# A change to a kernel

A Trainium2 kernel in raw Bass. Each change is traced through the code before it is run; then its result is given, and at the end why.

## The inputs

From the reference program:

~~~python
D_MODEL = 1024
BATCH = 1
SEQ = 128
DEPTH = 2
DEC_BATCH = 1
DEC_SEQ = 1024
PAST_LEN = 128
GRID_W = 64
N_MIXERS = 2
N_HYENA = (DEPTH + 1) // 2
N_SSD = DEPTH // 2
RMS_EPS = 1e-6
HY_SHORT_W = 3
HY_EMB = 33
HY_BANDS = (HY_EMB - 1) // 2
HY_HIDDEN = 64
HY_SHORT_DECAY_FRAC = 0.3
HY_LONG_DECAY_FRAC = 1.5
HY_DECAY_TARGET = 1e-2
HY_MAX_DECAY = math.log(HY_DECAY_TARGET) / HY_SHORT_DECAY_FRAC
HY_MIN_DECAY = math.log(HY_DECAY_TARGET) / HY_LONG_DECAY_FRAC
SSD_D_INNER = 2 * D_MODEL
SSD_HEAD_DIM = 64
SSD_HEADS = SSD_D_INNER // SSD_HEAD_DIM
SSD_GROUPS = 4
SSD_STATE = 128
SSD_CONV_W = 5
SSD_CHUNK = 128
SSD_XBC = SSD_D_INNER + 2 * SSD_GROUPS * SSD_STATE
SSD_IN = SSD_D_INNER + SSD_XBC + 2 * SSD_HEADS
N_EXPERTS = 16
EXPERT_FF = 1024
EC_FACTOR = 2
kernel_name = 'hybrid_hyena_ssd_expert_choice_dit_step'
~~~

The reference program's inputs, by name, type and shape:

~~~text
x_prompt: float32 [1, 128, 1024]
x_sample: float32 [1, 1024, 1024]
state_ssd: float32 [1, 1, 2, 32, 64, 128]
c: float32 [1, 1024]
c_ctx: float32 [1024]
norm_g: float32 [2, 2, 1024]
ada_w: float32 [2, 1024, 6144]
ada_b: float32 [2, 6144]
hy_in_w: float32 [1, 1024, 3072]
hy_in_b: float32 [1, 3072]
hy_short_w: float32 [1, 3, 3072]
hy_short_b: float32 [1, 3072]
hy_f_w1: float32 [1, 33, 64]
hy_f_b1: float32 [1, 64]
hy_f_w2: float32 [1, 64, 64]
hy_f_b2: float32 [1, 64]
hy_f_w3: float32 [1, 64, 2048]
hy_f_freq: float32 [1, 64]
hy_f_bias: float32 [1, 1024]
hy_out_w: float32 [1, 1024, 1024]
ssd_in_w: float32 [1, 1024, 5184]
ssd_conv_w: float32 [1, 5, 3072]
ssd_conv_b: float32 [1, 3072]
ssd_dt_bias: float32 [1, 2, 32]
ssd_A_log: float32 [1, 2, 32]
ssd_D: float32 [1, 32]
ssd_norm_g: float32 [1, 2048]
ssd_out_w: float32 [1, 2048, 1024]
moe_router: float32 [2, 1024, 16]
moe_w_gate: float32 [2, 16, 1024, 1024]
moe_w_up: float32 [2, 16, 1024, 1024]
moe_w_down: float32 [2, 16, 1024, 1024]
final_norm_g: float32 [1024]
~~~

## The kernel

This version passes the check below. Parts that the changes do not touch are left out, as marked.

~~~python
from contextlib import ExitStack
import numpy as np
import concourse.bass as bass
from concourse import mybir
F32 = mybir.dt.float32
F32R = mybir.dt.float32r
U32 = mybir.dt.uint32
ALU = mybir.AluOpType
ACT = mybir.ActivationFunctionType
AX = mybir.AxisListType
P = 128
D = 1024
KD = D // P
TILES = 9
# ... lines 15 to 20 left out
HALF = 512
# ... lines 22 to 37 left out
V_G1, V_A2, V_B2, V_G2 = range(4)
# ... lines 39 to 63 left out
    def sb(self, name, shape, dt=F32):
        return self.ctx.enter_context(self.nc.sbuf_tensor(self.prefix + name, shape, dt))
    def psum(self, name="banks"):
        return self.ctx.enter_context(self.nc.psum_tensor(self.prefix + name, [P, 8, HALF], F32))
    def sem(self, name):
        sem = self.nc.alloc_semaphore(name=self.prefix + name)
        self.sems.append(sem)
        return sem
ADA_SLOTS = 4
ADA_K = KD // ADA_SLOTS
# ... lines 74 to 82 stand in the diff
        self.ada = io["ada_w"].rearrange("l (u k p) n -> p l u k n", p=P, u=ADA_SLOTS)
    def load_ahead(self, sp, n):
        at, half = n * HALF, ADA_SLOTS // 2
        for v in range(2):
            us = slice(v * half, (v + 1) * half)
            sp.dma_start(self.ahead[:, n - 1, us, :, :], self.ada[:, 0, us, :, at:at + HALF]).then_inc(self.s_ahead[n - 1][v], 16)
    def load(self, sp, n):
        layer, at = EARLY_PIECES[n] // 12, EARLY_PIECES[n] % 12 * HALF
        for u in range(ADA_SLOTS):
            if n:
                sp.wait_ge(self.s_acc, (ADA_SLOTS * (n - 1) if n > FRONT_PIECES else 0) + u + 1)
            sp.dma_start(self.ring[:, u, :, :], self.ada[:, layer, u, :, at:at + HALF]).then_inc(self.s_in[u], 16)
    def product(self, pe, n, out):
        ahead = 1 <= n < FRONT_PIECES
        ring = self.ahead[:, n - 1, :, :, :] if ahead else self.ring
        for u in range(ADA_SLOTS):
            if not ahead:
                pe.wait_ge(self.s_in[u], 16 * (n - FRONT_PIECES + 2 if n else 1))
            elif u % 2 == 0:
                pe.wait_ge(self.s_ahead[n - 1][u // 2], 16)
            for k in range(ADA_K):
                for j in range(4):
                    ins = pe.matmul(out[32 * j:32 * j + 32, :], self.keep["cond_t"][:, u * ADA_K + k, :],
                                    ring[:, u, k, j * P:(j + 1) * P],
                                    start=(u == 0 and k == 0), stop=(u == ADA_SLOTS - 1 and k == ADA_K - 1))
            ins.then_inc(self.s_acc, 1)
    def finished(self, eng, n):
        eng.wait_ge(self.s_acc, ADA_SLOTS * (n + 1))
class LatePieces:
    def __init__(self, m, io, keep, pairs, room):
        self.io, self.keep, self.pairs, self.room = io, keep, pairs, room
        self.count = 2 * len(pairs)
        self.rows = m.sb("late_rows", [P, self.count, P])
        self.bias = m.sb("late_bias", [P, self.count, P])
        self.s_zero = m.sem("late_bias_zero")
        self.s_bias = m.sem("late_bias_in")
        self.s_in = [m.sem(f"late_piece_in{i}") for i in range(self.count)]
# ... lines 120 to 123 left out
    def load_bias(self, eng):
        eng.wait_ge(self.s_zero, 1)
        for i, (n, _) in enumerate(self.pairs):
            for c in range(2):
                eng.dma_start(self.bias[c::32, 2 * i:2 * i + 2, :], row_blocks(self.io["ada_b"][n // 12])[:, n % 12:n % 12 + 2, :]
                              ).then_inc(self.s_bias, 16)
    def load(self, eng):
        ada = self.io["ada_w"].rearrange("l (u k p) n -> p l u k n", p=P, u=ADA_SLOTS)
        for i in range(self.count):
            n = self.pairs[i // 2][0] + i % 2
            for v in range(2):
                us = slice(v * ADA_SLOTS // 2, (v + 1) * ADA_SLOTS // 2)
                eng.dma_start(self.room[:, i, us, :, :], ada[:, n // 12, us, :, n % 12 * HALF:(n % 12 + 1) * HALF]
                              ).then_inc(self.s_in[i], 16)
    def product(self, pe, i, out):
        pe.wait_ge(self.s_in[i], 32)
        for u in range(ADA_SLOTS):
            for k in range(ADA_K):
                for j in range(4):
                    ins = pe.matmul(out[32 * j:32 * j + 32, :], self.keep["cond_t"][:, u * ADA_K + k, :],
                                    self.room[:, i, u, k, j * P:(j + 1) * P],
                                    start=(u == 0 and k == 0), stop=(u == ADA_SLOTS - 1 and k == ADA_K - 1))
        ins.then_inc(self.s_acc, 1)
    def keep_rows(self, act, banks):
        act.wait_ge(self.s_acc, self.count)
        act.activation(self.rows[:, :, :], banks, ACT.Copy).then_inc(self.s_row, 1)
    def clear_bias(self, pool):
        pool.memset(self.bias[:, :, :], 0.0).then_inc(self.s_zero, 1)
    def add_bias(self, pool):
        pool.wait_ge(self.s_row, 1)
        pool.wait_ge(self.s_bias, 32 * len(self.pairs))
        pool.tensor_tensor(self.rows[:, :, :], self.rows[:, :, :], self.bias[:, :, :], ALU.add).then_inc(self.s_sum, 1)
    def store(self, eng):
        eng.wait_ge(self.s_sum, 1)
        for i, (n, which) in enumerate(self.pairs):
            for c in range(2):
                eng.dma_start(row_blocks(self.io["vec_dram"][n // 12, c, which]), self.rows[c::32, 2 * i:2 * i + 2, :]
                              ).then_inc(self.s_out, 16)
        eng.wait_ge(self.s_out, 32 * len(self.pairs))
def row_blocks(a):
    return a.rearrange("(n j w) -> j n w", j=4, w=P)
def phase_front(nc, io, keep):
    mod = keep["modulation"]
    rows = mod.rows
    with ExitStack() as ctx:
        m = Mem(nc, ctx, "front_")
        RING = 3
# ... lines 171 to 175 left out
        HF = 3
# ... lines 177 to 181 left out
        xr, pos, xn, junk = work[:, 0:RING, :], work[:, 3:5, :], work[:, 5:7, :], work[:, 7, :]
        hf = m.sb("h", [P, HF, KD, P])
        st = m.sb("stats", [P, 2, 3])
        pb = keep["first_banks"]
# ... lines 186 to 206 left out
        s_ea = m.sem("evicted_act")
        s_ed = m.sem("evicted_dve")
# ... lines 209 to 217 left out
        PARAM_BANK, MOD_BANK = 7, 4
# ... lines 219 to 226 left out
        with nc.Block() as block:
            @block.sync
            def _(sp):
                sp.dma_start(cond_rows[0:8, :], io["c_ctx"].rearrange("(k p) -> k p", p=P)).then_inc(s_c, 16)
                sp.dma_start(cond_rows[8:16, :], io["c"][0].rearrange("(k p) -> k p", p=P)).then_inc(s_c, 16)
                filt.load(sp)
                mod.load(sp, 0)
                for n in range(1, FRONT_PIECES):
                    mod.load_ahead(sp, n)
                for t in range(TILES):
# ... lines 237 to 239 left out
                    sp.dma_start(xr[:, b, :], src(t)).then_inc(s_x[b], 16)
# ... lines 241 to 247 left out
                mod.load(sp, FRONT_PIECES)
# ... lines 249 to 258 left out
            def _(act):
                def tile_stats(t):
# ... lines 261 to 268 left out
                    act.activation(junk, xr[:, t % RING, :], ACT.Square, accum_out=st[:, b, 0:1]).then_inc(s_sq, 1)
# ... lines 270 to 272 left out
                def tile_evict(t):
# ... lines 274 to 276 left out
                    if t >= HF:
                        act.wait_ge(s_lo, t - HF + 1)
                    for k in range(0, ACT_K):
                        gain, shift = args(t, k)
                        act.activation(hf[:, t % HF, k, :], turned_x(k),
                                       ACT.Identity, bias=shift, scale=gain).then_inc(s_ea, 1)
                def tile_lead(t):
                    if t == 0:
                        act.wait_ge(filt.s_mm, 2)
                    act.wait_ge(s_ea, ACT_K * (t + 1))
                    act.wait_ge(s_ed, (KD - ACT_K) * (t + 1))
                    act.activation(h_hi[:, :, t * P:(t + 1) * P], hf[:, t % HF, :, :], ACT.Copy).then_inc(s_hi, 1)
# ... lines 289 to 311 left out
            def _(pe):
# ... lines 313 to 322 left out
                mod.product(pe, 0, pb[:, PIECE_BANK[0], 0:P])
# ... lines 324 to 328 left out
                mod.product(pe, 1, pb[:, PIECE_BANK[1], 0:P])
                for n in range(2, FRONT_PIECES):
                    pe.wait_ge(s_row, n - 1)
                    mod.product(pe, n, pb[:, PIECE_BANK[n], 0:P])
                pe.wait_ge(s_row, FRONT_PIECES)
                for n in range(FRONT_PIECES):
# ... lines 335 to 338 left out
                for t in range(TILES):
                    pe.wait_ge(s_xn, t + 1)
                    if t:
                        pe.wait_ge(s_ea, ACT_K * t)
                        pe.wait_ge(s_ed, (KD - ACT_K) * t)
# ... lines 344 to 351 left out
            def _(dve):
# ... lines 353 to 360 left out
                def tile_position(t):
                    b = t % RING
                    if 0 < t < TILES:
                        dve.wait_ge(s_x[b], 16 * (t // RING + 1))
                        dve.wait_ge(s_pos[t % 2], 16 * ((t + 1) // 2))
                        dve.tensor_tensor(xr[:, b, :], xr[:, b, :], pos[:, t % 2, :], ALU.add).then_inc(s_add, 1)
                def tile_scale(t):
# ... lines 368 to 373 left out
                    dve.tensor_scalar(xn[:, b, :], xr[:, t % RING, :], st[:, b, 2:3], None, ALU.mult).then_inc(s_xn, 1)
                def tile_evict(t):
                    dve.wait_ge(s_xt, t + 1)
                    if t >= HF:
                        dve.wait_ge(s_lo, t - HF + 1)
                    for k in range(ACT_K, KD):
                        gain, shift = args(t, k)
                        dve.tensor_scalar(hf[:, t % HF, k, :], turned_x(k),
                                          gain, shift, ALU.mult, ALU.add).then_inc(s_ed, 1)
                def tile_rest(t):
                    dve.wait_ge(s_hi, t + 1)
                    dve.tensor_tensor(h_lo[:, :, t * P:(t + 1) * P], hf[:, t % HF, :, :],
# ... lines 386 to 401 left out
                turned = pb[:, MOD_BANK, :].rearrange("p (n j w) -> p n j w", n=FRONT_PIECES, j=4)
                for c in range(2):
                    modulation_columns(dve, keep, 0, c, slice(0, KD), turned[:, 0:2, :, c], turned[:, 2:4, :, c], s_gain)
# ... lines 405 to 428 left out
def phase_norm(nc, io, keep, layer):
    x_rows = io["x_dram"].rearrange("(t p) d -> t p d", p=P)
    with ExitStack() as ctx:
        m = Mem(nc, ctx, f"norm{layer}_")
        RING = 4
        xr = m.sb("x", [P, RING, D])
        xn = m.sb("xn", [P, 2, D])
        junk = m.sb("junk", [P, D])
        HF = 3
# ... lines 438 to 444 stand in the diff
        st = m.sb("stats", [P, 2, 3])
        pb = keep["ssd_banks"]
        s_x = [m.sem(f"x_in{b}") for b in range(RING)]
        s_warm = m.sem("root_table_in")
        s_sq = m.sem("squared")
        s_rt = m.sem("root")
        s_rc = m.sem("reciprocal")
        s_xn = m.sem("scaled")
        s_tr = m.sem("transposed")
        s_ea = m.sem("evicted_act")
        s_ed = m.sem("evicted_dve")
# ... lines 456 to 461 stand in the diff
        with nc.Block() as block:
            @block.sync
            def _(sp):
                for t in range(TILES):
                    b = t % RING
                    if t >= RING:
                        sp.wait_ge(s_xn, t - RING + 1)
                    sp.dma_start(xr[:, b, :], x_rows[t]).then_inc(s_x[b], 16)
                    if t == LOADS_BEHIND:
                        ssd_first(sp, io, keep)
            @block.scalar
            def _(act):
                def tile_stats(t):
# ... lines 475 to 478 left out
                    if t >= 2:
                        act.wait_ge(s_rc, t - 1)
                    act.activation(junk[:, :], xr[:, t % RING, :], ACT.Square, accum_out=st[:, b, 0:1]).then_inc(s_sq, 1)
                    act.wait_ge(s_sq, t + 1)
                    act.activation(st[:, b, 1:2], st[:, b, 0:1], ACT.Sqrt, bias=keep["eps"][:, 0:1], scale=1.0 / D
                                   ).then_inc(s_rt, 1)
                def tile_evict(t):
                    act.wait_ge(s_tr, t + 1)
                    if t >= HF:
# ... lines 488 to 494 stand in the diff
                    act.wait_ge(s_ed, 4 * t + 4)
                    act.activation(h_hi[:, :, t * P:(t + 1) * P], hf[:, t % HF, :, :], ACT.Copy).then_inc(s_hi, 1)
                act.activation(junk[:, 0:1], keep["eps"][:, 0:1], ACT.Sqrt).then_inc(s_warm, 1)
                act.wait_ge(s_warm, 1)
                tile_stats(0)
                for t in range(TILES + 2):
                    if t + 1 < TILES:
                        tile_stats(t + 1)
                    if 1 <= t <= TILES:
# ... lines 504 to 506 left out
                    if t == DT_SPLIT_AT:
                        act.wait_ge(keep["s_ssd_wdt"], 48)
                        act.activation(dt_split[:, 0, :, :], wdt[:, :, :], ACT.Copy).then_inc(s_dts, 1)
                    if t == SPLIT_AT:
# ... lines 511 to 513 left out
            def _(pe):
                def project(q, piece, ks):
                    if q is None:
                        pe.wait_ge(s_dts, 2)
                    else:
                        pe.wait_ge(s_wl, q + 1)
                    pe.wait_ge(s_lo, 3 * piece + 3)
                    out = (lambda piece: pb[0:2 * HEADS, 3 + piece, 0:THIRD]) if q is None else (
                        lambda piece: pb[:, piece, 0:THIRD])
                    parts = [dt_split[:, part, :, :] if q is None else split[:, 0, part, :, :] for part in range(2)]
# ... lines 524 to 534 stand in the diff
                        for q, piece, ks in THIRDS_BEHIND[t]:
                            project(q, piece, ks)
            @block.vector
            def _(dve):
                def tile_scale(t):
                    b = t % 2
                    dve.wait_ge(s_rt, t + 1)
                    dve.reciprocal(st[:, b, 2:3], st[:, b, 1:2]).then_inc(s_rc, 1)
                    dve.wait_ge(s_rc, t + 1)
                    if t >= 2:
                        dve.wait_ge(s_tr, t - 1)
                    dve.tensor_scalar(xn[:, b, :], xr[:, t % RING, :], st[:, b, 2:3], None, ALU.mult).then_inc(s_xn, 1)
                def tile_evict(t):
                    dve.wait_ge(s_tr, t + 1)
                    if t >= HF:
# ... lines 550 to 556 stand in the diff
                    dve.tensor_tensor(h_lo[:, :, t * P:(t + 1) * P], hf[:, t % HF, :, :],
                                      h_hi[:, :, t * P:(t + 1) * P].bitcast(F32), ALU.subtract).then_inc(s_lo, 1)
                for t in range(TILES + 3):
                    if t < TILES:
                        tile_scale(t)
                    if t >= 3:
                        tile_rest(t - 3)
                    if 1 <= t <= TILES:
                        tile_evict(t - 1)
                    if t == DT_SPLIT_AT + 1:
# ... lines 567 to 569 left out
                    if t == SPLIT_AT + 1:
# ... lines 571 to 578 left out
def phase_hyena_in(nc, io, keep):
    mod = keep["modulation"]
    rows = mod.rows
    with ExitStack() as ctx:
# ... lines 583 to 592 left out
        pb = keep["first_banks"]
# ... lines 594 to 602 left out
        s_ur = m.sem("u_rows_ready")
        s_x0 = [m.sem(f"x0_stored{b}") for b in range(2)]
        s_us = [m.sem(f"u_stored{b}") for b in range(2)]
        s_row = m.sem("piece_in_rows")
        s_gin = m.sem("gains_in")
        s_ar = m.sem("a_rows_ready")
        s_gain = m.sem("gain_columns_ready")
        s_vec = m.sem("vectors_stored")
        prm = keep["prm"]
# ... lines 612 to 618 stand in the diff
        def store_x0(eng, blk, stored):
            eng.dma_start(x0_dram[blk], out[:, 2, :]).then_inc(stored, 16)
        def store_u(eng, blk, stored):
            eng.dma_start(u_dram[:, :, blk * P:(blk + 1) * P], u_rows[:, blk % 2, :, :]).then_inc(stored, 16)
        def piece_out(q):
            return pb[:, bank(q), THIRD:HALF]
        def turned_out(q):
            return pb[:, bank(q) + 1, THIRD:HALF]
        def turned_piece(q):
            n = q - 2 - FIRST_1
            return n if 0 <= n < FRONT_PIECES else None
        with nc.Block() as block:
            @block.sync
            def _(sp):
                for layer in range(2):
                    for c in range(2):
                        sp.dma_start(rows[c::32, 2 * layer:2 * layer + 2, :], row_blocks(io["norm_g"][layer, 1])).then_inc(s_gin, 16)
                def vectors(layer):
# ... lines 637 to 643 stand in the diff
                for q in range(HY_TILES):
                    if q + 3 < HY_TILES:
                        sp.wait_ge(s_lo, q + 1)
                        hyena_weights(sp, io, keep, q + 3)
                    if q + 1 < LAST:
                        mod.load(sp, q + 1 + FRONT_PIECES)
                    if q == FIRST_1 + 1:
                        vectors(0)
                    if q == LAST + 1:
# ... lines 653 to 659 stand in the diff
                store_u(sp, LAST_BLOCK, keep["s_last_stored"])
            @block.tensor
            def _(pe):
                def project(q):
                    pe.wait_ge(s_lo, q + 1)
                    if q >= 2:
                        pe.wait_ge(s_ev, q - 1)
                        pe.wait_ge(s_row, min(q - 1, LAST))
                    product3(pe, lambda piece: pb[:, bank(q) + piece, 0:THIRD],
# ... lines 669 to 685 left out
                for q in range(HY_TILES):
                    project(q)
                    turn_piece(q)
                    if q < LAST:
                        mod.product(pe, q + FRONT_PIECES, piece_out(q))
# ... lines 691 to 745 left out
            def _(dve):
# ... lines 747 to 750 left out
                def piece(q):
                    n = q + FRONT_PIECES
                    mod.finished(dve, n)
                    turned = turned_piece(q)
                    if turned is not None:
                        ks = slice(4 * (turned % 2), 4 * (turned % 2) + 4)
                        cols = turned_out(q).rearrange("p (n j w) -> p n j w", n=1, j=4)
                        for c in range(2):
                            modulation_columns(dve, keep, 1, c, ks, cols[:, :, :, c] if turned < 2 else None,
                                               cols[:, :, :, c] if turned >= 2 else None, s_gain)
                    at = EARLY_PIECES[n]
# ... lines 762 to 816 left out
class Filter:
    PIECES = 3
    WIDTH = FOLD // PIECES
    def __init__(self, nc, m, io, filt, prm, columns, later, mod):
        self.io, self.filt, self.col = io, filt, columns
        self.bias, self.freq = [prm[:, 3, F_ROW + n:F_ROW + n + 1] for n in range(2)], prm[:, 3, F_ROW + 2:F_ROW + 3]
        with ExitStack() as until_lead:
            self.z, arg, turns = [until_lead.enter_context(nc.sbuf_tensor("filter_" + name, shape, F32)) for name, shape in
                                  (("clock", [HY_EMB, TAPS]), ("angle", [P, FOLD]), ("turns", [P, FOLD]))]
            mod.ahead = until_lead.enter_context(nc.sbuf_tensor("pieces_ahead", [P, FRONT_PIECES - 1, ADA_SLOTS, ADA_K, HALF], F32))
# ... lines 827 to 837 left out
    def load(self, eng):
        io, s_in = self.io, self.s_in
        eng.dma_start(self.z[:, :], io["zfeat"]).then_inc(s_in, 16)
        eng.dma_start(self.w1[:, :], io["hy_f_w1"][0]).then_inc(s_in, 16)
        for half in range(2):
            at = slice(half * HY_HID, (half + 1) * HY_HID)
            eng.dma_start(self.w2[at, :], io["hy_f_w2"][0]).then_inc(s_in, 16)
# ... lines 845 to 917 left out
def phase_long_conv(nc, io, keep):
    with ExitStack() as ctx:
# ... lines 920 to 941 left out
        pb = m.psum()
# ... lines 943 to 969 left out
        def fwd(which, group, part, half, c):
            wide = 256 if group < 2 else 768
            at = GROUP_AT[group] + (which * 2 + c) * wide + (part * 128 if group < 2 else part * 256 + half * 128)
            return rates[:, at:at + P]
        with nc.Block() as block:
# ... lines 975 to 1005 left out
            def _(pe):
# ... lines 1007 to 1014 left out
                def transform(order, leading, trailing, ctx_parts, ready, counter, free, h):
                    for at, blk in enumerate(order):
# ... lines 1017 to 1019 left out
                        for part in (RE, IM):
# ... lines 1021 to 1024 left out
                            else:
                                group, half = 2 + (blk - 2) // 2, blk % 2
                                own, other = (0, 1) if part == RE else (1, 0)
                                for which, table in ((own, 0), (other, 1 + part)):
                                    src = 2 * (group - 1) + which
# ... lines 1030 to 1033 left out
                        for which in range(2):
                            for part, table, lead, _ in terms:
                                pe.matmul(pb[:, lo + part, :], fwd(which, *table), lead, start=part not in seen, stop=False)
# ... lines 1037 to 1300 left out
class Router:
    COLS = 32
    BATCHES = ((0, 5), (5, TILES))
    def __init__(self, m, io, keep, layer, pb, turn_bank, part_bank, small_bank):
        self.io, self.keep, self.layer = io, keep, layer
        self.turned = pb[:, turn_bank:turn_bank + 2, :]
# ... lines 1307 to 1324 left out
        self.s_vec = m.sem("vectors_in")
# ... lines 1326 to 1328 left out
        self.s_h = m.sem("h_ready")
# ... lines 1330 to 1341 left out
    def load(self, sp):
        io, layer = self.io, self.layer
        sp.wait_ge(self.s_pad, 1)
        sp.dma_start(self.wr[:, :, 0:EXPERTS], io["moe_router"][layer].rearrange("(k p) e -> p k e", p=P)).then_inc(self.s_wr, 16)
        for c in range(2):
            for n, which in enumerate((V_A2, V_B2)):
                sp.dma_start(self.vec[:, c, n, :], io["vec_dram"][layer, c, which:which + 1, :].partition_broadcast(P)
                             ).then_inc(self.s_vec, 16)
    def store(self, pool, t):
        pool.wait_ge(self.s_h, t + 1)
        pool.dma_start(self.h_rows[t], self.hr[:, t % 2, :]).then_inc(self.s_hs[t % 2], 16)
# ... lines 1353 to 1355 left out
    def stats(self, act, t, x):
# ... lines 1357 to 1359 left out
        if t >= 2:
            act.wait_ge(self.s_h, t - 1)
# ... lines 1362 to 1365 left out
    def keep_turned(self, act, t):
# ... lines 1367 to 1369 left out
        act.activation(self.ht[:, :, :].rearrange("p (a k) c -> p a (k c)", a=2), self.turned, ACT.Copy).then_inc(self.s_ht, 1)
# ... lines 1371 to 1379 left out
    def turn(self, pe, t):
        pe.wait_ge(self.s_h, t + 1)
        if t:
            pe.wait_ge(self.s_ht, t)
        for k in range(KD):
            ins = pe.transpose(self.turned[:, k // 4, (k % 4) * P:(k % 4 + 1) * P], self.hr[:, t % 2, k * P:(k + 1) * P],
# ... lines 1386 to 1422 left out
    def rows(self, dve, ch, t, x):
        b, c = t % 2, CTX if t == 0 else LATENT
        st, hr, vec = self.st, self.hr, self.vec
        if t == 0:
            dve.wait_ge(self.s_vec, 64)
# ... lines 1428 to 1433 left out
        dve.tensor_tensor(hr[:, b, :], hr[:, b, :], vec[:, c, 1, :], ALU.add).then_inc(self.s_h, 1)
# ... lines 1435 to 1454 left out
def phase_hyena_out(nc, io, keep):
    x_rows = io["x_dram"].rearrange("(t p) d -> t p d", p=P)
    with ExitStack() as ctx:
# ... lines 1458 to 1464 left out
        xr = m.sb("x", [P, 3, D])
        t1 = m.sb("t1", [P, 2, D])
        pos = m.sb("pos", [P, 2, D])
        pb = m.psum()
        router = Router(m, io, keep, 0, pb, 4, 6, 7)
        late = LatePieces(m, io, keep, OUT_PIECES, keep["hyena_work"][:, :].rearrange(
            "p (i u k n) -> p i u k n", i=2, u=ADA_SLOTS, k=ADA_K))
        LATE_LOAD, LATE_BANK = 5, 2
# ... lines 1473 to 1492 left out
        with nc.Block() as block:
            @block.sync
            def _(sp):
# ... lines 1496 to 1500 left out
                def load_x(t):
                    b = t % 3
                    if t >= 3:
                        sp.wait_ge(s_st[b], 16 * (t // 3))
                        sp.wait_ge(router.s_h, t - 2)
                    sp.dma_start(xr[:, b, :], io["x_prompt"][0] if t == 0 else io["x_sample"][0, (t - 1) * P:t * P, :]
# ... lines 1507 to 1514 left out
                for c in range(2):
                    sp.dma_start(gate[:, c, :], io["vec_dram"][0, c, V_G1:V_G1 + 1, :].partition_broadcast(P)).then_inc(s_gate, 16)
# ... lines 1517 to 1519 left out
                router.load(sp)
                load_x(2)
                late.load_bias(sp)
                for t in range(3, TILES):
                    if t == LATE_LOAD:
                        sp.wait_ge(s_lo, piece_count(1, W_PIECES - 1))
                        late.load(sp)
                    load_g(t)
                    load_x(t)
                late.store(sp)
            @block.scalar
            def _(act):
# ... lines 1532 to 1545 left out
                for t in range(TILES + 2):
# ... lines 1547 to 1550 left out
                    if t == TILES:
                        late.keep_rows(act, pb[:, LATE_BANK, 0:2 * P].rearrange("p (a c) -> p a c", c=P))
                    if t < TILES:
                        act.wait_ge(s_sum, t + 1)
                        router.stats(act, t, xr[:, t % 3, :])
# ... lines 1556 to 1561 left out
            def _(pool):
                late.clear_bias(pool)
                for t in range(TILES):
                    pool.wait_ge(s_sum, t + 1)
                    pool.dma_start(x_rows[t], xr[:, t % 3, :]).then_inc(s_st[t % 3], 16)
                    router.store(pool, t)
                late.add_bias(pool)
# ... lines 1569 to 1572 left out
            def _(pe):
# ... lines 1574 to 1587 left out
                for t in range(TILES + 2):
# ... lines 1589 to 1592 left out
                    if t == TILES:
                        pe.wait_ge(s_t, TILES - 1)
                        for i in range(late.count):
                            late.product(pe, i, pb[:, LATE_BANK, i * P:(i + 1) * P])
# ... lines 1597 to 1607 left out
            def _(dve):
# ... lines 1609 to 1619 left out
                def position(t):
                    if 0 < t < TILES:
                        dve.wait_ge(s_x[t % 3], 16 * (t // 3 + 1))
                        dve.wait_ge(s_pos[t % 2], 16 * ((t + 1) // 2))
                        dve.tensor_tensor(xr[:, t % 3, :], xr[:, t % 3, :], pos[:, t % 2, :], ALU.add).then_inc(s_xp, 1)
                def residual(t):
# ... lines 1626 to 1633 left out
                    dve.tensor_tensor(xr[:, t % 3, :], xr[:, t % 3, :], t1[:, t % 2, :], ALU.add).then_inc(s_sum, 1)
# ... lines 1635 to 1642 left out
                for t in range(TILES + 2):
                    if t < TILES:
                        residual(t)
                        router.rows(dve, ch, t, xr[:, t % 3, :])
# ... lines 1647 to 1665 left out
class Choice:
    def __init__(self, m, keep, pb):
        SEG = 64 + EXPERTS
        self.keep, self.pb = keep, pb
# ... lines 1670 to 1672 left out
        self.late = m.sb("late_half", [EXPERTS, 2, CAP_LAT])
# ... lines 1674 to 1679 left out
        pb, keep, vals, idxf, four = self.pb, self.keep, self.vals, self.idxf, self.four
# ... lines 1681 to 1687 left out
    def choose(self, dve, ch):
        SEG = 64 + EXPERTS
        cur, vals, idx, idxf = self.keep["cur"], self.vals, self.idx, self.idxf
        late, early, ctx_top, four = self.late, self.early, self.ctx_top, self.four
# ... lines 1692 to 1698 left out
        ch.step(dve.tensor_copy(late[:, 0, :], vals[32:32 + EXPERTS, ::-1]))
        ch.step(dve.tensor_scalar(late[:, 1, :], idxf[32:32 + EXPERTS, ::-1], float(HALF), None, ALU.add))
# ... lines 1701 to 1703 left out
        ch.step(dve.tensor_tensor(early[:, :], vals[first, :], late[:, 0, :], ALU.is_ge))
        ch.link(dve.tensor_tensor(idxf[first, :], idxf[first, :], late[:, 1, :], ALU.subtract))
        ch.step(dve.tensor_tensor(vals[first, :], vals[first, :], late[:, 0, :], ALU.max))
# ... lines 1707 to 1711 left out
        ch.link(dve.tensor_tensor(idxf[first, :], idxf[first, :], late[:, 1, :], ALU.add))
        dve.memset(early[0:1, 0:1], 0.0).then_inc(self.s_top, 1)
    def tables(self, dve):
        keep, pb = self.keep, self.pb
# ... lines 1716 to 1726 left out
def phase_choose(nc, io, keep, layer):
    with ExitStack() as ctx:
        m = Mem(nc, ctx, f"choose{layer}_")
        pb = m.psum()
        choice = Choice(m, keep, pb)
        late = LatePieces(m, io, keep, CHOOSE_PIECES, m.sb("late_room", [P, 4, ADA_SLOTS, ADA_K, HALF]))
        LATE_BANK = 1
        s_dve = m.sem("dve")
        with nc.Block() as block:
            @block.sync
            def _(sp):
                def weights(j):
                    sp.dma_start(keep["ring"][:, j, :, :], expert_piece(io, layer, j, 0)).then_inc(keep["s_ring"][j], 16)
                weights(0)
                weights(1)
                late.load_bias(sp)
# ... lines 1743 to 1749 stand in the diff
                late.add_bias(pool)
# ... lines 1751 to 1756 stand in the diff
                    late.product(pe, i, pb[:, LATE_BANK, i * P:(i + 1) * P])
                choice.turn(pe)
            @block.vector
            def _(dve):
                ch = Chain(dve, s_dve)
                choice.choose(dve, ch)
                choice.tables(dve)
def phase_route(nc, io, keep, layer):
    x_rows = io["x_dram"].rearrange("(t p) d -> t p d", p=P)
    h_rows = io["h_dram"].rearrange("(t p) d -> t p d", p=P)
    with ExitStack() as ctx:
# ... lines 1768 to 1771 left out
        xr = m.sb("x", [P, TILES, D])
# ... lines 1773 to 1775 left out
        vec = m.sb("vec", [P, 2, 2, D])
        wr = m.sb("router", [P, KD, COLS])
        adder = m.sb("adder", [P, EXPERTS])
        parts = m.sb("parts", [P, 2, P])
        st = m.sb("stats", [P, 3, TILES])
        top = m.sb("top", [P, 3, TILES])
        lg = m.sb("logits", [P, TILES, EXPERTS])
        ex = m.sb("ex", [P, TILES, EXPERTS])
        aff = m.sb("aff", [P, TILES, EXPERTS])
# ... lines 1785 to 1790 stand in the diff
        s_vec = [m.sem(f"vectors_in{c}") for c in range(2)]
        s_x = [m.sem(f"x_in{t}") for t in range(TILES)]
        s_sq = m.sem("squared")
        s_rt = m.sem("root")
        s_dve = m.sem("dve")
        s_add = m.sem("adder_ready")
        s_h = m.sem("h_ready")
        s_hs = [m.sem(f"h_stored{b}") for b in range(H_RING)]
        s_tr = m.sem("h_transposed")
# ... lines 1800 to 1809 left out
        with nc.Block() as block:
            @block.sync
            def _(sp):
                def vectors(c):
                    for n, which in enumerate((V_A2, V_B2)):
                        sp.dma_start(vec[:, c, n, :], io["vec_dram"][layer, c, which:which + 1, :].partition_broadcast(P)
                                     ).then_inc(s_vec[c], 16)
                def load_x(t):
                    sp.dma_start(xr[:, t, :], x_rows[t]).then_inc(s_x[t], 16)
                load_x(0)
                vectors(CTX)
                load_x(1)
                vectors(LATENT)
                load_x(2)
                sp.wait_ge(s_pad, 1)
                sp.dma_start(wr[:, :, 0:EXPERTS], io["moe_router"][layer].rearrange("(k p) e -> p k e", p=P)).then_inc(s_wr, 16)
                for t in range(3, TILES):
                    if t >= TILES - 2:
                        sp.wait_ge(keep["s_scan_x_stored"][t % 2], 16 * (t // 2 + 1))
# ... lines 1829 to 1841 stand in the diff
                    act.wait_ge(s_x[t], 16)
                    if t:
                        act.wait_ge(s_sq, t)
                    act.activation(junk[:, :], xr[:, t, :], ACT.Square, accum_out=st[:, 0, t:t + 1]).then_inc(s_sq, 1)
                    act.wait_ge(s_sq, t + 1)
                    act.activation(st[:, 1, t:t + 1], st[:, 0, t:t + 1], ACT.Sqrt, bias=keep["eps"][:, 0:1], scale=1.0 / D
                                   ).then_inc(s_rt, 1)
                def turned(t):
                    act.wait_ge(s_tr, t + 1)
                    if t >= 2:
                        act.wait_ge(s_pt, t - 1)
                    act.activation(ht[:, t % 2, :, :].rearrange("p (a k) c -> p a (k c)", a=2),
                                   pb[:, 2 * (t % 2):2 * (t % 2) + 2, :], ACT.Copy).then_inc(s_ht, 1)
# ... lines 1855 to 1863 left out
                stats(0)
                stats(1)
                for t in range(TILES + 1):
                    if t + 2 < TILES:
                        stats(t + 2)
                    if t < TILES:
                        turned(t)
                    if t:
                        keep_parts(t - 1)
# ... lines 1873 to 1878 stand in the diff
                    pe.wait_ge(s_h, t + 1)
                    if t >= 2:
                        pe.wait_ge(s_ht, t - 1)
                    for k in range(KD):
                        ins = pe.transpose(pb[:, 2 * (t % 2) + k // 4, (k % 4) * P:(k % 4 + 1) * P],
                                           hr[:, t % H_RING, k * P:(k + 1) * P], keep["ident"][:, :])
                    ins.then_inc(s_tr, 1)
                def partial_logits(t):
                    pe.wait_ge(s_ht, t + 1)
# ... lines 1888 to 1909 left out
                for t in range(TILES + 2):
                    if t < TILES:
                        turn(t)
                    if t == 1:
                        pe.wait_ge(s_wr, 16)
                    if 1 <= t <= TILES:
                        partial_logits(t - 1)
                    if t == 2:
                        pe.wait_ge(s_add, 1)
                    if t >= 2:
                        logits(t - 2)
# ... lines 1921 to 1926 stand in the diff
                ch = Chain(dve, s_dve)
                dve.memset(wr[:, :, :], 0.0).then_inc(s_pad, 1)
                ch.link(dve.memset(cur[:, 0, :], -1.0))
                dve.tensor_reduce(adder[:, :], keep["ident"].rearrange("p (j f) -> p f j", f=COLS)[:, 0:EXPERTS, :], AX.X, ALU.add
                                  ).then_inc(s_add, 1)
                def rows(t):
                    b, c = t % H_RING, CTX if t == 0 else LATENT
                    if t < 2:
                        dve.wait_ge(s_vec[c], 32)
# ... lines 1936 to 1940 left out
                    ch.link(dve.scalar_tensor_tensor(hr[:, b, :], xr[:, t, :], st[:, 2, t:t + 1], vec[:, c, 0, :],
                                                     ALU.mult, ALU.mult))
                    dve.tensor_tensor(hr[:, b, :], hr[:, b, :], vec[:, c, 1, :], ALU.add).then_inc(s_h, 1)
# ... lines 1944 to 1984 left out
def phase_experts(nc, io, keep, layer):
    with ExitStack() as ctx:
# ... lines 1987 to 2000 left out
        pb = m.psum()
# ... lines 2002 to 2047 left out
        with nc.Block() as block:
            @block.sync
            def _(sp):
                sp.dma_start(g2[:, :], io["vec_dram"][layer, LATENT, V_G2:V_G2 + 1, :].partition_broadcast(P)).then_inc(s_g2, 16)
                for j in range(4):
                    sp.dma_start(g2c[32 * j:32 * j + 32, :],
                                 io["vec_dram"][layer, CTX, V_G2:V_G2 + 1, j * QUARTER:(j + 1) * QUARTER].partition_broadcast(32)
# ... lines 2055 to 2172 left out
            def _(act):
                def keep_rows(e1):
                    act.wait_ge(s_tx, e1)
                    act.activation(xt[:, 0:4, 0:CAP_LAT], pb[:, 4, :].rearrange("p (a c) -> p a c", c=P), ACT.Copy
                                   ).then_inc(s_xt, 1)
                    act.activation(xt[:, 4:8, 0:CAP_LAT], pb[:, 5, :].rearrange("p (a c) -> p a c", c=P), ACT.Copy
                                   ).then_inc(s_xt, 1)
                    act.activation(xt[:, :, CAP_LAT:SLOTS], pb[:, 6, 0:P].rearrange("p (a c) -> p a c", c=CAP_CTX), ACT.Copy
                                   ).then_inc(s_xt, 1)
# ... lines 2182 to 2214 left out
                def expert(e, last):
# ... lines 2216 to 2227 left out
                    if not last:
                        keep_rows(e + 2)
                keep_rows(1)
# ... lines 2231 to 2383 left out
def phase_ssd_in(nc, io, keep):
    with ExitStack() as ctx:
# ... lines 2386 to 2398 left out
        pb = keep["ssd_banks"]
# ... lines 2400 to 2461 left out
        with nc.Block() as block:
            @block.sync
            def _(sp):
# ... lines 2465 to 2475 left out
                def keep_rows(g):
                    for part in range(3):
                        wait_taken(sp, unit(g, U_X[3] + part))
                    sp.dma_start(io["xrow_dram"][:, :, g * GW:(g + 1) * GW].rearrange("t p c -> p t c"), xrow).then_inc(s_xs, 16)
# ... lines 2480 to 2490 left out
                def load(q):
                    if q < TILES_IN:
                        sp.wait_ge(s_lo, q - SSD_RING + 1)
                        ssd_weight(sp, io, keep, q)
                load_init(0)
                load(SSD_RING)
                load(SSD_RING + 1)
                for q in range(TILES_IN):
                    if q >= LEAD_IN:
# ... lines 2500 to 2504 left out
                        if j == 6:
                            keep_rows(g)
# ... lines 2507 to 2512 left out
                    load(q + SSD_RING + 2)
# ... lines 2514 to 2519 left out
            def _(pe):
# ... lines 2521 to 2530 left out
                def turn_rates(which):
                    for t in range(LAST_TILE):
                        ins = pe.transpose(side(U_TURN + which)[:, t * 64:(t + 1) * 64], S(which)[:, t * P:(t + 1) * P],
                                           ident[0:64, 0:64])
                    ins.then_inc(s_unit, 1)
                def turn_last():
                    wait_empty(pe, U_LAST)
                    for which in range(2):
                        ins = pe.transpose(side(U_LAST)[:, which * 64:(which + 1) * 64], S(which)[:, LAST_TILE * P:TOK],
# ... lines 2540 to 2642 left out
            def _(act):
# ... lines 2644 to 2686 left out
                def keep_rows(n):
                    u, (t0, t1) = U_ROWS + n, ROW_PARTS[n]
                    act.wait_ge(s_unit, u + 1)
                    act.activation(S(2)[:, t0 * P:t1 * P], side(u)[0:2 * HEADS, 0:(t1 - t0) * P], ACT.Copy).then_inc(s_side[u % 2], 1)
# ... lines 2691 to 2739 left out
                def middle(q):
# ... lines 2741 to 2743 left out
                    if q == 4:
                        for n in range(3):
                            keep_rows(n)
# ... lines 2747 to 2777 left out
            def _(dve):
# ... lines 2779 to 2798 left out
                def keep_rates(which):
                    u = U_TURN + which
                    dve.wait_ge(s_unit, u + 1)
                    dve.tensor_copy(rates[:, 0:LAST_TILE, which, :], side(u).rearrange("p (a c) -> p a c", c=64)
                                    ).then_inc(s_side[u % 2], 1)
                def keep_last():
                    dve.wait_ge(s_unit, U_LAST + 1)
                    for which in range(2):
                        ins = dve.tensor_copy(rates[:, LAST_TILE, which, :], side(U_LAST)[:, which * 64:(which + 1) * 64])
# ... lines 2808 to 2918 left out
def phase_scan(nc, io, keep):
    x_rows = io["x_dram"].rearrange("(t p) d -> t p d", p=P)
    N = TILES * GROUPS
    RING = 3
    with ExitStack() as ctx:
# ... lines 2924 to 2938 left out
        xr = m.sb("x", [P, 2, D])
# ... lines 2940 to 2942 left out
        pb = m.psum()
# ... lines 2944 to 2948 left out
        s_st = keep["s_scan_x_stored"]
# ... lines 2950 to 2981 left out
        with nc.Block() as block:
            @block.sync
            def _(sp):
                def load(n):
                    t, g, r = n // GROUPS, n % GROUPS, n % RING
                    if n >= RING:
                        sp.wait_ge(s_zg, n - RING + 1)
                    src = bass.AP(io["row_dram"].tensor, (t * 2 * HEADS + g * GH) * P, [[0, P], [HEADS * P, 2], [1, GH * P]])
                    sp.dma_start(cum[:, r, :, :, :].rearrange("p d h l -> p d (h l)"), src).then_inc(s_cum[r], 16)
                    sp.dma_start(xbc[:, r, :, :], io["xbc_dram"][t, :, g, :, :]).then_inc(s_in[r], 16)
                    sp.dma_start(xg[:, r, :], io["xrow_dram"][t, :, g * GW:(g + 1) * GW]).then_inc(s_in[r], 16)
                    if t:
                        sp.dma_start(sg[:, r, :, :], io["s_dram"][t, :, g, :, :]).then_inc(s_in[r], 16)
                    sp.dma_start(zg[:, r, :, :], io["z_dram"][t, :, 4 * g:4 * g + 4, :]).then_inc(s_in[r], 16)
                def load_x(t):
                    if t >= 2:
                        sp.wait_ge(s_st[t % 2], 16 * (t // 2))
                    sp.dma_start(xr[:, t % 2, :], x_rows[t]).then_inc(s_x[t % 2], 16)
                def store_x(t):
                    sp.wait_ge(s_sum, t + 1)
                    sp.dma_start(x_rows[t], xr[:, t % 2, :]).then_inc(s_st[t % 2], 16)
                wsrc = io["ssd_out_w"][0].rearrange("(k p) n -> p k n", p=P)
                for n in range(N):
                    load(n)
                    if n < GROUPS:
                        sp.dma_start(w[:, 4 * n:4 * n + 4, :], wsrc[:, 4 * n:4 * n + 4, :]).then_inc(s_w[n], 16)
                    if n in (6, 8):
                        c = CTX if n == 6 else LATENT
                        sp.dma_start(gate[:, c, :], io["vec_dram"][1, c, V_G1:V_G1 + 1, :].partition_broadcast(P)
# ... lines 3011 to 3116 left out
            def _(dve):
# ... lines 3118 to 3165 left out
                def residual(t):
# ... lines 3167 to 3179 left out
                    dve.tensor_tensor(xr[:, t % 2, :], xr[:, t % 2, :], tmp[:, :], ALU.add).then_inc(s_sum, 1)
# ... lines 3181 to 3206 left out
def build(nc, io):
    with ExitStack() as ctx:
        m = Mem(nc, ctx)
        tri = m.sb("tri", [P, 5, P])
        keep = {
# ... lines 3212 to 3220 left out
            "s_scan_x_stored": [m.sem(f"scan_x_stored{b}") for b in range(2)],
# ... lines 3222 to 3247 left out
        ring = early.sb("ring", [P, ADA_SLOTS, ADA_K, HALF])
# ... lines 3249 to 3252 left out
        with ExitStack() as inner:
            early = Mem(nc, inner, "hyin_early_")
            keep["modulation"] = Modulation(io, keep, ring, early.sb("mod_rows", [P, 24, P]),
                                            [early.sem(f"ada_in{u}") for u in range(ADA_SLOTS)], early.sem("ada_summed"))
# ... lines 3257 to 3261 left out
            keep["modulation"].s_ahead = [[early.sem(f"piece{n}_in{v}") for v in range(2)] for n in range(1, FRONT_PIECES)]
# ... lines 3263 to 3358 left out
    io = {n[3:]: nc.dram_tensor(n, a.shape, F32, kind="ExternalInput").ap() for n, a in arrays.items()}
# ... lines 3360 to 3362 left out
def kernel(**inputs):
# ... lines 3364 to 3366 left out
    arrays, io = lay_out(nc, inputs)
    build(nc, io)
    r = run_bass_kernel_spmd(nc, [arrays], core_ids=[0])
    return tuple(r.results[0][f"out_{n}"] for n in OUTPUTS)
~~~

## The check

Each version is built for the chip and then run in the instruction-level simulator with its race detector on. The run must end, and the outputs must be finite and agree with the reference within bounds. A version can fail by a data race, a semaphore race, a deadlock, NaN or inf, wrong values, a read of memory that it has not written, or a refusal by the build. The simulator fills memory that was never written with NaN and refuses most reads of bytes that still belong to an earlier tile. The race detector takes semaphore waits and drains, with what follows from them, as order. Queue order serves between TensorE's matmuls and transposes, except in the row-tile case below; on another engine it does not order a compute instruction's write after an earlier compute instruction's read, whatever the distance. It also counts as data races, when nothing orders them, two engines on one PSUM bank and 32-partition quadrant, reads included; two matmuls from different row tiles of one tiling mode into one bank and quadrant; and two Pool instructions in which different Q7 cores both read or both write the same 16 partitions, the cores being counted from each operand's start partition. A wait on an engine's compute instruction covers its earlier compute instructions. Most reads of SBUF or PSUM bytes last written under another tensor's name are refused, padding included.

## Change 1, to the kernel above

~~~diff
--- before.py
+++ after.py
@@ -74,9 +74,10 @@
 FRONT_PIECES = 4
 F_ROW = 16
 COND_PAD = 32
-EARLY_PIECES = tuple(range(16)) + (20, 21)
+EARLY_PIECES = tuple(range(10)) + (12, 13, 14, 15, 20, 21)
 OUT_PIECES = ((16, V_G1),)
-CHOOSE_PIECES = ((18, V_B2), (22, V_G2))
+CHOOSE_PIECES = ((18, V_B2), (10, V_G2))
+ROUTE_PIECES = ((22, V_G2),)
 class Modulation:
     def __init__(self, io, keep, ring, rows, s_in, s_acc):
         self.keep, self.ring, self.rows, self.s_in, self.s_acc = keep, ring, rows, s_in, s_acc
@@ -438,7 +439,7 @@
         hf = m.sb("h", [P, HF, KD, P])
         w, split, wdt, dt_split = keep["ssd_w"], keep["ssd_split"], keep["ssd_wdt"], keep["ssd_dt_split"]
         s_wh, s_wl, s_dts = keep["s_ssd_lead"], keep["s_ssd_rest"], keep["s_ssd_dt_split"]
-        LOADS_BEHIND, DT_SPLIT_AT, SPLIT_AT = RING - 1, 3, 4
+        LOADS_BEHIND, DT_SPLIT_AT, SPLIT_AT = RING + 1, 3, 4
         FIRST, SECOND = range(0, KD // 2), range(KD // 2, KD)
         THIRDS_BEHIND = {5: ((None, 0, FIRST),), 6: ((None, 0, SECOND),), 7: ((0, 0, FIRST),),
                          8: ((0, 0, SECOND), (None, 1, range(KD)), (0, 1, range(KD)))}
@@ -456,6 +457,8 @@
         s_hi = m.sem("leading_ready")
         s_lo = m.sem("trailing_ready")
         h_hi, h_lo = keep["h_parts"]
+        def turned(t, k):
+            return pb[:, ((6, 7), (2, 5))[t % 2][k // 4], (k % 4) * P:(k % 4 + 1) * P]
         def args(t, k):
             c = CTX if t == 0 else LATENT
             return keep["gain1"][:, layer, c, k:k + 1], keep["shift1"][:, layer, c, k:k + 1]
@@ -488,7 +491,7 @@
                         act.wait_ge(s_lo, t - HF + 1)
                     for k in range(0, 4):
                         gain, shift = args(t, k)
-                        act.activation(hf[:, t % HF, k, :], pb[:, 6 + k // 4, (k % 4) * P:(k % 4 + 1) * P],
+                        act.activation(hf[:, t % HF, k, :], turned(t, k),
                                        ACT.Identity, bias=shift, scale=gain).then_inc(s_ea, 1)
                 def tile_lead(t):
                     act.wait_ge(s_ea, 4 * t + 4)
@@ -524,11 +527,11 @@
                     product3(pe, out, parts, lambda w_, k: w_[:, k, :], keep["h_parts"], third, ks, (piece,))
                 for t in range(TILES):
                     pe.wait_ge(s_xn, t + 1)
-                    if t:
-                        pe.wait_ge(s_ea, 4 * t)
-                        pe.wait_ge(s_ed, 4 * t)
+                    if t >= 2:
+                        pe.wait_ge(s_ea, 4 * (t - 1))
+                        pe.wait_ge(s_ed, 4 * (t - 1))
                     for k in range(KD):
-                        ins = pe.transpose(pb[:, 6 + k // 4, (k % 4) * P:(k % 4 + 1) * P],
+                        ins = pe.transpose(turned(t, k),
                                            xn[:, t % 2, k * P:(k + 1) * P], keep["ident"][:, :])
                     ins.then_inc(s_tr, 1)
                     if t in THIRDS_BEHIND:
@@ -550,7 +553,7 @@
                         dve.wait_ge(s_lo, t - HF + 1)
                     for k in range(4, KD):
                         gain, shift = args(t, k)
-                        dve.tensor_scalar(hf[:, t % HF, k, :], pb[:, 6 + k // 4, (k % 4) * P:(k % 4 + 1) * P],
+                        dve.tensor_scalar(hf[:, t % HF, k, :], turned(t, k),
                                           gain, shift, ALU.mult, ALU.add).then_inc(s_ed, 1)
                 def tile_rest(t):
                     dve.wait_ge(s_hi, t + 1)
@@ -612,7 +615,7 @@
         x0_dram, u_dram = io["x0_dram"], io["u_dram"]
         LAST_BLOCK = HY_TILES // 3 - 1
         LAST = len(EARLY_PIECES) - FRONT_PIECES
-        FIRST_1 = 12 - FRONT_PIECES
+        FIRST_1 = EARLY_PIECES.index(12) - FRONT_PIECES
         A_ROWS_AT = (10 - FRONT_PIECES, LAST)
         def bank(q):
             return 3 * (q % 2)
@@ -637,7 +640,7 @@
                     at = 12 * layer
                     sp.wait_ge(s_row, LAST if layer else FIRST_1)
                     sp.wait_ge(s_ar, 2 * layer + 2)
-                    for which, n in ((V_A2, 8),) if layer else ((V_G1, 4), (V_B2, 6), (V_A2, 8), (V_G2, 10)):
+                    for which, n in ((V_A2, 8),) if layer else ((V_G1, 4), (V_B2, 6), (V_A2, 8)):
                         for c in range(2):
                             sp.dma_start(row_blocks(io["vec_dram"][layer, c, which]), rows[c::32, at + n:at + n + 2, :]
                                          ).then_inc(s_vec, 16)
@@ -653,7 +656,7 @@
                         vectors(1)
                 mod.finished(sp, len(EARLY_PIECES) - 1)
                 conv_first(sp, io, keep)
-                sp.wait_ge(s_vec, 16 * 10)
+                sp.wait_ge(s_vec, 16 * 8)
                 sp.wait_ge(s_cv, HY_TILES)
                 store_x0(sp, LAST_BLOCK, keep["s_last_stored"])
                 sp.wait_ge(s_ur, HY_TILES)
@@ -1743,7 +1746,6 @@
                 late.load(sp)
                 for j in range(2, PIECES):
                     weights(j)
-                late.store(sp)
             @block.gpsimd
             def _(pool):
                 late.clear_bias(pool)
@@ -1751,6 +1753,7 @@
             @block.scalar
             def _(act):
                 late.keep_rows(act, pb[:, LATE_BANK, :].rearrange("p (a c) -> p a c", c=P))
+                late.store(act)
             @block.tensor
             def _(pe):
                 for i in range(late.count):
@@ -1785,6 +1788,9 @@
         cur = keep["cur"]
         pb = m.psum()
         PART_BANK, SUM_BANK, TURN_BANK = 4, 6, 7
+        LATE_BANK = 1
+        late = LatePieces(m, io, keep, ROUTE_PIECES, xr[:, 0:8, :].rearrange("p t d -> p (t d)").rearrange(
+            "p (i u k n) -> p i u k n", i=2, u=ADA_SLOTS, k=ADA_K))
         choice = Choice(m, keep, pb)
         s_wr = m.sem("router_in")
         s_pad = m.sem("router_padded")
@@ -1829,13 +1835,20 @@
                     load_x(t)
                 for j in range(PIECES):
                     sp.dma_start(keep["ring"][:, j, :, :], expert_piece(io, layer, j, 0)).then_inc(keep["s_ring"][j], 16)
+                late.load_bias(sp)
+                sp.wait_ge(s_h, TILES)
+                late.load(sp)
                 for b in range(H_RING):
                     sp.wait_ge(s_hs[b], 16 * ((TILES - b + H_RING - 1) // H_RING))
             @block.gpsimd
             def _(pool):
+                for t in (TILES - 2, TILES - 1):
+                    pool.wait_ge(keep["s_scan_x_stored"][t % 2], 16 * (t // 2 + 1))
+                late.clear_bias(pool)
                 for t in range(TILES):
                     pool.wait_ge(s_h, t + 1)
                     pool.dma_start(h_rows[t], hr[:, t % H_RING, :]).then_inc(s_hs[t % H_RING], 16)
+                late.add_bias(pool)
             @block.scalar
             def _(act):
                 def stats(t):
@@ -1873,6 +1886,8 @@
                     if t == TILES - 2:
                         exps(0)
                 exps(1)
+                late.keep_rows(act, pb[:, LATE_BANK, 0:2 * P].rearrange("p (a c) -> p a c", c=P))
+                late.store(act)
             @block.tensor
             def _(pe):
                 def turn(t):
@@ -1921,6 +1936,8 @@
                     if t == TILES:
                         affinities(0)
                 affinities(1)
+                for i in range(late.count):
+                    late.product(pe, i, pb[:, LATE_BANK, i * P:(i + 1) * P])
                 choice.turn(pe)
             @block.vector
             def _(dve):
~~~

### Trace

1. The diff, hunk by hunk.
- Constants: `EARLY_PIECES` drops 10 and 11 (18 entries to 16); `CHOOSE_PIECES` takes `(10, V_G2)` in place of `(22, V_G2)`; new `ROUTE_PIECES = ((22, V_G2),)`.
- `phase_norm`: `LOADS_BEHIND` 3 to 5, so `ssd_first` is issued later.
- New `turned(t, k)`: banks 6, 7 for even t; banks 2, 5 for odd t.
- ScalarE evict reads `turned`.
- TensorE waits on `s_ea`, `s_ed` relaxed to `4 * (t - 1)`; transposes write `turned`.
- VectorE evict reads `turned`.
- `phase_hyena_in`: `FIRST_1` becomes `index(12) - 4`.
- `vectors(0)` loses `(V_G2, 10)`.
- `s_vec` wait 160 to 128.
- `phase_choose`: `late.store` leaves the sync queue.
- It is added on ScalarE after `keep_rows`.
- `phase_route`: `LATE_BANK = 1`, a `LatePieces` whose room is `xr[:, 0:8, :]`.
- Sync: `load_bias`, wait `s_h`, `late.load`. GpSimd: waits, `clear_bias`, `add_bias`.
- ScalarE: `keep_rows`, `store`.
- TensorE: `late.product` into bank 1.

2. `phase_norm` banks. Does a transpose overwrite a bank still being evicted? Tile t shares banks with tile t-2. Each engine adds 4 per tile, so tile t-2 is evicted at `4 * (t - 1)`: t=2 waits 4, t=5 waits 16, t=8 waits 28. The waits match. ScalarE reads k 0..3 (bank 6 or 2), VectorE k 4..7 (bank 7 or 5), so the two evictors use separate banks.

3. Do banks 2 and 5 meet `project`? It writes `pb[0:2 * HEADS, 3 + piece]` or `pb[:, piece]`. `THIRDS_BEHIND` holds pieces 0 and 1 only: banks 0, 1, 3, 4. Banks 2 and 5 belong to piece 2, absent from the table. Their last transposes are tile 7's, and tile 7 is evicted before `s_lo` reaches 8 (`tile_rest` waits `s_hi`, `tile_lead` waits `s_ea`, `s_ed`). A piece 2 projection waits `s_lo >= 9` or lies in a later phase, whose lines are left out.

4. `LOADS_BEHIND = 5`. Can `ssd_first` close a cycle? It follows the load of t=5, which waits `s_xn >= 2`; that is `tile_scale(1)`, early on VectorE. ScalarE waits `s_ssd_wdt >= 48` at trip 3. The load of t=6 waits `s_xn >= 3`, from `tile_scale(2)`, which needs `tile_stats(2)` (trip 1) and `s_tr >= 1`. None of these depends on the weights, so the chain advances. The body of `ssd_first` is left out.

5. `phase_hyena_in` counts. `LAST` 14 becomes 12, `FIRST_1` 8 becomes 6, `A_ROWS_AT = (6, 12)`. Pieces q=0..5 are 4..9; q=6..11 are 12..15, 20, 21. `vectors(0)` at q=7 waits `s_row >= 6`, which covers pieces 4..9, all that V_G1, V_B2 and V_A2 read. Piece 9 is done at q=5, before `A_ROWS_AT[0] = 6`, and its position is unchanged. `turned_piece(q) = q - 8` gives q=8..11 for the pieces made at q=6..9, two trips behind as before. Stores: 3×2 + 1×2 = 8 DMAs, 128, equal to `16 * 8`. The gains at `rows[:, 0:4]` are untouched.

6. `phase_choose`. Pair `(10, V_G2)`: `n // 12 = 0`, columns 10 and 11, stored to `vec_dram[0, c, V_G2]`, first read by `phase_experts` of layer 0. `store` waits `s_sum >= 1`, raised by GpSimd after `s_row` from the preceding `keep_rows`: no cycle. It ends with `s_out >= 64` for four DMAs. ScalarE may issue a plain DMA, by the Trainium skill, DMA: Bandwidth & Descriptors. `vec_dram[1, c, V_G2]` is now stored in `phase_route`, with `s_out >= 32`, before the experts of layer 1 read it.

7. Room shape. `xr[:, 0:8]` is 8192 fp32 per partition; i·u·k·n = 2·4·2·512 = 8192. It is written under the name of `xr`, so the matmul reads are legal. New SBUF is `late_rows` and `late_bias`, 1 KiB each.

8. Does `late.load` overwrite `xr` while it is read? Readers: ScalarE's `Square` in `stats(t)`, VectorE's `scalar_tensor_tensor` in `rows(t)`. `sp.wait_ge(s_h, TILES)` waits on the last instruction of `rows(8)`, which covers the earlier VectorE reads. For ScalarE, `rows(8)` needs `st[:, 2, 8]`, formed from `s_rt`; that wait is in left-out lines 1936 to 1940, and the root of tile 8 follows all the squares. The earlier DMA writes of `xr` were waited on through `s_x[t]`. On the printed lines the overwrite is ordered.

9. `clear_bias` writes a fresh buffer that may lie over memory of `phase_scan`, whose last two x stores may still be in flight. GpSimd waits `s_scan_x_stored[1] >= 64` (t=7: tiles 1, 3, 5, 7) and `[0] >= 80` (t=8), the full counts. `late.rows` is written after `s_acc`, which follows sync's same waits through `s_in`. `load_bias` waits `s_zero`; `add_bias` waits `s_row` and `s_bias >= 32` for two DMAs. The memset is ordered before the add through that DMA chain.

10. Bank 1. Who used it before? `turn(t)` writes bank `2 * (t % 2) + k // 4`: banks 0, 1 for even t. `turn(8)` fills bank 1, and ScalarE's `turned(8)` reads banks 0 and 1, raising `s_ht` to 9. `partial_logits(8)` runs at trip 9 with `pe.wait_ge(s_ht, 9)`, ahead of `late.product` on the TensorE queue. That wait orders the late matmuls after the read.

11. The late matmuls and their reader. Piece 0 writes columns 0:128, piece 1 columns 128:256, each quadrant j opened by `start` at u=0, k=0. The second `start` clears the bank's bits, not its data, by the Trainium skill, PSUM — Partial Sum Buffer, and group 0 is complete by then since matmuls finish in program order. All use rows from partition 0, one row tile. `keep_rows` waits `s_acc >= 2` and reads 0:256, all written. `cond_t` lives in `keep` and `phase_choose` already reads it; whether it lasts to layer 1 depends on left-out lines 3212 to 3247.

12. Can bank 1 collide with `choice.turn` or `choice.tables`? `keep_rows` runs while TensorE goes on to `choice.turn`. Its bank is in left-out lines 1681 to 1687. `Choice(m, keep, pb)` takes no bank argument, and in `phase_choose` the same object sits beside `LATE_BANK = 1` with all 512 columns filled by late pieces just before `choice.turn`. A `Choice` bank of 1 would overwrite those, so it uses another. `PART_BANK`, `SUM_BANK` and `TURN_BANK` are named 4, 6, 7.

13. Deadlock in `phase_route`? `late.product` waits `s_in >= 32`, from sync after `s_h >= 9` and `s_zero`. VectorE's `rows` do not need the late pieces. `exps(1)` precedes `keep_rows` on ScalarE and feeds `affinities(1)`, which precedes the products. GpSimd's `add_bias` follows its h stores. The chain has no cycle.

14. Weighing. No fault follows from the printed lines. The riskiest new access is `late.load` over `xr`, closed by `sp.wait_ge(s_h, TILES)`; next is the bank 1 write, closed by `pe.wait_ge(s_ht, t + 1)` at t=8. The remaining doubt lies in left-out counts tied to `FIRST_1` and `LAST`. The forecast is a pass.

Verdict before the run: it passes the check (chance of passing: 70 in 100).

### Result

The version passed the check. It also gave the right result on a Trainium2 chip.

## Why change 1 passed

A near version read memory that it had not written, or went out of bounds:

~~~text
RuntimeError: Attempt to read data for sbuf tensor scan_x (id: 137) accessed memory that's potentially conflicting with
  - route1_late_bias (line 65, 
~~~

From that version to this one:

~~~diff
--- before.py
+++ after.py
@@ -1843,4 +1843,6 @@
             @block.gpsimd
             def _(pool):
+                for t in (TILES - 2, TILES - 1):
+                    pool.wait_ge(keep["s_scan_x_stored"][t % 2], 16 * (t // 2 + 1))
                 late.clear_bias(pool)
                 for t in range(TILES):
~~~

The riskiest new access was GpSimd's `pool.memset(self.bias[:, :, :], 0.0)` in `clear_bias`, now the first write GpSimd makes in `phase_route`. The message shows that `route1_late_bias` shares SBUF bytes with `scan_x`. It does not name the reading instruction. That is likely `store_x` of `phase_scan`, whose last DMAs out of `xr[:, t % 2, :]` can still be in flight when the next phase begins.

In the near version nothing on GpSimd preceded the memset, so the bytes could change owner before that store read them. The check refuses most reads of bytes last written under another tensor's name.

The added `pool.wait_ge(keep["s_scan_x_stored"][t % 2], 16 * (t // 2 + 1))` waits for 64 on the odd semaphore (tiles 1, 3, 5, 7) and 80 on the even one (tiles 0, 2, 4, 6, 8), the full counts. The Trainium skill, DMA: Bandwidth & Descriptors, states that only the full completion count shows that a DMA has finished.

The sync queue already held the same waits before `load_x(t)` for the last two tiles, but they order only that queue and what waits on it, and the memset waited on nothing. `late.rows` and the bias DMAs come after them through `s_in` and `s_acc`, or through queue position. The near version on a chip: not run.

The trace in hindsight. Step 9 decided it: it suspected that `late_bias` lies over `phase_scan` memory, and its counts of 64 and 80 are right. The near version's message confirms the overlap.

Step 9 holds: its "fresh buffer" is a new tensor, and the same sentence allows that its bytes lie over `phase_scan` memory, which the message shows to be `scan_x`.

Step 14 named `late.load` over `xr` as "the riskiest new access" and omitted the memset, the write whose missing order made the near version's read of `scan_x` fail.

Steps 3, 4, 5, 8, 11 and 12 rested partly on left-out lines: the piece 2 projection, `ssd_first`, the counts tied to `FIRST_1` and `LAST`, the `s_rt` wait, the lifetime of `cond_t`, the bank of `Choice`. The pass settles these for the simulator, and the chip gave the right result.

To carry over. When a change adds an SBUF buffer to a phase and writes it at the head of an engine's queue, check whether the previous phase leaves stores in flight from memory the buffer may reuse. The writing engine has to be ordered after those stores, as it is by a wait for their full semaphore counts, its own or through something that follows another engine's wait for them, since a wait on another queue alone does not order it.
